# A change to a kernel

A Trainium2 kernel in Tile for eight cores. Each change is traced through the code before it is run; then its result is given, and at the end why.

## The inputs

From the reference program:

~~~python
D_MODEL = 1024
BATCH = 1
SEQ = 2048
DEPTH = 1
D_MIX = 2 * D_MODEL
HEAD_DIM = 64
A_WIDTH = D_MIX // 4
A_HEADS = A_WIDTH // HEAD_DIM
B_WIDTH = D_MIX // 4
B_HEADS = B_WIDTH // HEAD_DIM
C_WIDTH = D_MIX // 2
C_HEADS = C_WIDTH // HEAD_DIM
CONV_A_WIDTH = 31
GMLP_CHUNK = 128
SSM_STATE = 128
SSM_GROUPS = 2
SSM_CONV = 4
SSD_CHUNK = 128
D_CONV_C = C_WIDTH + 2 * SSM_GROUPS * SSM_STATE
D_IN_PROJ = 2 * A_WIDTH + 2 * B_WIDTH + C_WIDTH + D_CONV_C + C_HEADS
D_FF = 4 * D_MODEL
EPS = 1e-5
kernel_name = "hybrid_conv_gmlp_ssd_trunk"
_first_inputs = setup_float32
_narrow_inputs = setup_float32
~~~

The reference program's inputs, by name, type and shape, before any split over the cores:

~~~text
x: bfloat16 [1, 2048, 1024]
norm1_g: bfloat16 [1, 1024]
w_in: bfloat16 [1, 1024, 4624]
conv_a_w: bfloat16 [1, 31, 512]
conv_a_b: bfloat16 [1, 512]
ln_a_g: bfloat16 [1, 512]
ln_a_b: bfloat16 [1, 512]
ln_b_g: bfloat16 [1, 512]
ln_b_b: bfloat16 [1, 512]
w_spatial: bfloat16 [1, 8, 128, 128]
b_spatial: bfloat16 [1, 8, 128]
conv_c_w: bfloat16 [1, 4, 1536]
conv_c_b: bfloat16 [1, 1536]
dt_bias: bfloat16 [1, 16]
a_log: bfloat16 [1, 16]
d_skip: bfloat16 [1, 16]
norm_c_g: bfloat16 [1, 1024]
w_out: bfloat16 [1, 2048, 1024]
norm2_g: bfloat16 [1, 1024]
w_ff1: bfloat16 [1, 1024, 4096]
w_ff2: bfloat16 [1, 4096, 1024]
final_g: bfloat16 [1024]
~~~

## The kernel

This version passes the check below. Parts that the changes do not touch are left out, as marked.

~~~python
import concourse.bass as bass
from concourse import mybir
from concourse.libnrt import PhysicalAddress, get_dma_mask_from_physical, logical_to_physical_core_id
from contextlib import ExitStack
AF = mybir.ActivationFunctionType
ALU = mybir.AluOpType
AX = mybir.AxisListType
BF = mybir.dt.bfloat16
F32 = mybir.dt.float32
EPS = 1e-5
P = 128
HALO = 4
TOK = 256
NT = HALO + TOK
AH = 32
NA = AH + TOK
LNEXP = "natural_log_exp_and_others"
def input_shard_spec():
    return {}
def kernel(tc, ins, outs):
    nc = tc.nc
    out = outs[0]
    x = ins["x"]
    w_in, w_out, w1, w2 = ins["w_in"], ins["w_out"], ins["w_ff1"], ins["w_ff2"]
    ALL = [list(range(8))]
    def bc(ap, n):
        return ap.unsqueeze(2).to_broadcast([ap.shape[0], ap.shape[1], n])
    h64 = lambda ap: ap.rearrange("p (h d) -> p h d", d=64)
    f2 = lambda ap: ap.rearrange("p a b -> p (a b)")
    with ExitStack() as st:
        st.enter_context(tc.manual_schedule())
        cst = st.enter_context(tc.sbuf_pool(name="cst", bufs=1))
        wp = st.enter_context(tc.sbuf_pool(name="wp", bufs=1))
        ps = st.enter_context(tc.psum_pool(name="ps", bufs=1))
        drm = st.enter_context(tc.tile_pool(name="drm", bufs=1, space=bass.MemoryType.DRAM))
        midst = ExitStack()
        mid = midst.enter_context(tc.sbuf_pool(name="mid", bufs=1))
        def wtile():
            return wp.tile([P, 4096], BF, name="wring", tag="w", bufs=6)
        def psum(dt=F32, w=512):
            return ps.tile([P, w], dt, name="pst", tag="ps", bufs=4)
        def pacc(dt=F32, w=512):
            return ps.tile([P, w], dt, name="pac", tag="acc", bufs=4)
        nc.scalar.preload_act_table_set(LNEXP)
        wx = [wtile().rearrange("p (k c) -> p k c", k=8)]
        def load_wx0(k0, k1, c0):
            nc.sync.dma_start(out=wx[0][:, k0:k1, c0 : c0 + 256],
                              in_=w_in[0, k0 * P : k1 * P, 4096 + c0 : 4096 + c0 + 256].rearrange("(k p) c -> p k c", p=P))
        load_wx0(0, 4, 0)
        psp, pact = nc.sync.partition_id(), nc.scalar.partition_id()
        xt = mid.tile([P, 2, 1024], BF, name="xt", tag="b4k", bufs=2)
        xh = cst.tile([HALO, 1024], BF, name="xh")
        rg = cst.tile([8, P], BF, name="rg")
# ... lines 54 to 56 left out
        nc.sync.dma_start(out=xh[:], in_=x[0, bass.ds(((psp + 7) % 8) * TOK + (TOK - HALO), HALO), :])
        def load_win(c0, ncol, eng=nc.sync, parts=1):
            t = wtile()
            v = t[:, : 8 * ncol].rearrange("p (k c) -> p k c", k=8)
            n = ncol // parts
            for i in range(parts):
                eng.dma_start(out=v[:, :, i * n : (i + 1) * n],
                              in_=w_in[0, :, c0 + i * n : c0 + (i + 1) * n].rearrange("(k p) c -> p k c", p=P))
            return v
        def load_rows(w, r0, kn):
            t = wtile()
            v = t[:].rearrange("p (k c) -> p k c", k=kn)
            nc.sync.dma_start(out=v, in_=w[0, r0 : r0 + kn * P, :].rearrange("(k p) c -> p k c", p=P))
            return v
        rb = cst.tile([88, P], BF, name="rb")
        nc.vector.memset(rb[0:8, :], 0.0)
        rc = cst.tile([16, 4, 32], BF, name="rc")
        ra = cst.tile([P, 4, 32], BF, name="ra")
        def vec_rows(r0, ap, n, eng=None):
            (eng or nc.gpsimd).dma_start(out=rb[r0 : r0 + n, :], in_=ap.rearrange("(t p) -> t p", p=P))
        nc.gpsimd.dma_start(out=rb[40:88, :], in_=ins["conv_c_w"][0, :, :].rearrange("k (t p) -> (k t) p", p=P))
# ... lines 78 to 86 left out
        wdt = cst.tile([P, 8, 16], BF, name="wdt")
        nc.sync.dma_start(out=wdt[:], in_=w_in[0, :, 4608:4624].rearrange("(k p) c -> p k c", p=P))
        wx.append(load_win(3072, 512))
        wx.append(load_win(3072 + 512, 512))
        wag = [None, None]
        wag[1] = load_win(512, 512)
        ident = cst.tile([P, P], BF, name="ident")
        nc.gpsimd.memset(ident[:], 0.0)
        nc.gpsimd.affine_select(out=ident[:], in_=ident[:], compare_op=ALU.not_equal, fill=1.0, base=0,
                                pattern=[[-1, P]], channel_multiplier=1)
        sm16 = cst.tile([P, 3, 16], BF, name="sm16")
        for i, n in enumerate(("dt_bias", "a_log", "d_skip")):
            nc.gpsimd.dma_start(out=sm16[:, i, :], in_=ins[n][0, :].partition_broadcast(P))
        oneb = cst.tile([P, P], BF, name="oneb")
        nc.vector.memset(oneb[:], 1.0)
        epst = cst.tile([P, 1], F32, name="epst")
        nc.vector.memset(epst[:], EPS)
        ss = cst.tile([P, 4], F32, name="ss")
        nc.vector.memset(ss[:], 1.0)
        onef = cst.tile([P, P], F32, name="onef")
        nc.vector.memset(onef[:], 1.0)
        rtab = cst.tile([P, 16], F32, name="rtab")
        nc.vector.memset(rtab[:, 0:8], 1.0)
        nc.vector.memset(rtab[:, 8:16], 0.0)
        upf = cst.tile([P, P], F32, name="upf")
        nc.gpsimd.affine_select(out=upf[:], in_=onef[:], compare_op=ALU.is_ge, fill=0.0, base=0,
                                pattern=[[1, P]], channel_multiplier=-1)
        mneg = cst.tile([P, P], BF, name="mneg")
# ... lines 115 to 118 left out
        bxs = mid.tile([P, 1024], BF, name="bxs", tag="xnh2")
        nc.gpsimd.dma_start(out=bxs[:], in_=ins["conv_c_b"][0, 0:1024].partition_broadcast(P))
        blk = cst.tile([P, P], BF, name="blk")
# ... lines 122 to 124 left out
        dsel = cst.tile([P, 16], BF, name="dsel")
# ... lines 126 to 129 left out
        dmask = mid.tile([P, 16, P], BF, name="dmask", tag="dmask")
        nc.gpsimd.tensor_copy(dmask[:], bc(dsel[:], P))
        rmask = cst.tile([P, 8], F32, name="rmask")
# ... lines 133 to 139 left out
        xn = mid.tile([P, 2, 1024], BF, name="xn", tag="b4k", bufs=2)
        xnh = mid.tile([HALO, 1024], BF, name="xnh", tag="xnh")
        rstd = cst.tile([P, 3], F32, name="rstd")
# ... lines 143 to 147 left out
        g1 = cst.tile([P, 8], F32, name="g1")
        nc.vector.tensor_copy(g1[:], ptg1[:, :8])
        hT = mid.tile([P, 8, NT], BF, name="hT", tag="hT")
        hS = mid.tile([P, 8, NT], BF, name="hS")
        xT = cst.tile([P, 8, TOK], BF, name="xT")
# ... lines 153 to 160 left out
        dg = cst.tile([P, NT], F32, name="dg")
        for k in range(8):
            src, g = pts[k // 2][:, (k % 2) * NT : (k % 2 + 1) * NT], g1[:, k : k + 1]
            nc.vector.tensor_scalar(hT[:, k, :], src, g, None, op0=ALU.mult)
        for c in range(2):
            nc.vector.tensor_scalar(dg[:, HALO + c * P : HALO + (c + 1) * P], ident[:], rstd[:, c : c + 1], None, op0=ALU.mult)
        nc.vector.tensor_scalar(dg[0:HALO, 0:HALO], ident[0:HALO, 0:HALO], rstd[0:HALO, 2:3], rmask[0:HALO, 0:1],
                                op0=ALU.mult, op1=ALU.mult)
        acp = mid.tile([P, 2, P], BF, name="acp")
        nc.vector.memset(acp[:], 0.0)
        Tc = mid.tile([P, 2, P], BF, name="Tc")
        Wc = mid.tile([P, 2, P], BF, name="Wc")
        nc.vector.memset(Tc[64:128], 1.0)
        nc.vector.memset(Wc[0:64], 1.0)
        xb = mid.tile([P, 12, 260], BF, name="xb", tag="xb")
        xs = mid.tile([P, 2, 1024], BF, name="xs", tag="hT")
        btc = mid.tile([P, 2, 256], BF, name="btc")
        bct = mid.tile([P, 4, TOK], BF, name="bct")
        def proj_xbc(t, mid_=None):
            pp = psum()
            src, ks = (hT, (0, 1, 2, 3, 4, 5, 6, 7)) if t < 5 else (hS, (4, 5, 6, 7, 0, 1, 2, 3))
            for n, k in enumerate(ks):
                if n == (6 if t == 6 else 4) and mid_:
                    mid_()
                nc.tensor.matmul(pp[:, 0:260], lhsT=wx[t // 4][:, k, (t % 4) * P : (t % 4 + 1) * P],
                                 rhs=src[:, k, HALO - 4 : NT], start=(n == 0), stop=(n == 7))
            if t != 2:
                proj_evac(t, pp)
            return pp
        def proj_evac(t, pp):
            if t >= 5:
                (nc.vector.tensor_copy if t == 11 else nc.scalar.copy)(xb[:, (t + 8) % 12, :], pp[:, 0:260])
                return
            nc.vector.tensor_tensor(xb[:, (t + 8) % 12, :], pp[:, 0:260], rB[:, HALO - 4 : NT], ALU.mult)
        def conv_tc(dst, c, t0, n, mid_=None):
            pp = psum()
            for i in range(n):
                if i == 2 and mid_:
                    mid_()
                for j in range(4):
                    nc.tensor.matmul(pp[:, i * P : (i + 1) * P], lhsT=xb[:, t0 + i, 1 + j + c * P : 1 + j + (c + 1) * P],
                                     rhs=dgc[:, t0 + i, j, :], start=(i == 0 and j == 0), stop=(j == 3), skip_group_check=True)
            nc.vector.tensor_tensor(pp[:], pp[:], bxs[:, t0 * P : (t0 + n) * P], ALU.add)
            nc.scalar.activation(dst, pp[:, : n * P], AF.Silu)
# ... lines 205 to 208 left out
        for k in range(8):
            for t, pp in enumerate((pp0, pp1)):
                nc.tensor.matmul(pp[:, 0:260], lhsT=wx[0][:, k, t * P : (t + 1) * P], rhs=hT[:, k, HALO - 4 : NT],
                                 start=(k == 0), stop=(k == 7))
        pp2, prb = None, psum()
        def row_scales():
            nc.tensor.matmul(prb[:, 0:HALO], lhsT=onef[0:HALO, :], rhs=dg[0:HALO, 0:HALO], start=True, stop=False,
                             skip_group_check=True)
            nc.tensor.matmul(prb[:, HALO:NT], lhsT=onef[:], rhs=dg[:, HALO:NT], start=False, stop=True, skip_group_check=True)
        pp2 = proj_xbc(2, row_scales)
        rB = cst.tile([P, NT], F32, name="rB")
# ... lines 220 to 223 left out
        def scale_h(eng, k):
            eng.tensor_tensor(hS[:, k], hT[:, k], rB[:].unsqueeze(1).to_broadcast([P, k.stop - k.start, NT]), ALU.mult)
        scale_h(nc.gpsimd, slice(4, 8))
        i32 = cst.tile([P, 32], BF, name="i32")
# ... lines 228 to 239 left out
        pv = cst.tile([P, 88], F32, name="pv")
# ... lines 241 to 244 left out
        wcc = cst.tile([P, 16], BF, name="wcc")
# ... lines 246 to 249 left out
        dgp = mid.tile([P, 16, 32], BF, name="dgp")
        nc.gpsimd.tensor_tensor(dgp[:], bc(wcc[:], 32), i32[:].unsqueeze(1).to_broadcast([P, 16, 32]), ALU.mult)
        dgc = mid.tile([P, 8, 4, P], BF, name="dgc", tag="dgc")
        def conv_diag(t):
            nc.gpsimd.affine_select(out=dgc[:, t, :, :], in_=wc[:, :, t : t + 1].to_broadcast([P, 4, P]),
                                    compare_op=ALU.is_equal, fill=0.0, base=0, pattern=[[0, 4], [-1, P]],
                                    channel_multiplier=1)
        for t in range(2):
            conv_diag(t)
        negA = cst.tile([P, 16], F32, name="negA")
        nc.scalar.activation(negA[:], sm16[:, 1, :], AF.Exp)
        dtr = cst.tile([P, 2, 16], F32, name="dtr")
# ... lines 262 to 264 left out
        dte = cst.tile([P, 2, 16], F32, name="dte")
# ... lines 266 to 269 left out
        dt = cst.tile([P, 2, 16], F32, name="dt")
        nc.vector.scalar_tensor_tensor(out=dt[:], in0=dtr[:], scalar=0.0, in1=dte[:], op0=ALU.max, op1=ALU.add)
        dta = cst.tile([P, 2, 16], F32, name="dta")
# ... lines 273 to 275 left out
        xb4 = mid.tile([P, 16, TOK], BF, name="xb4", tag="big")
# ... lines 277 to 282 left out
        pa = psum()
        nc.tensor.matmul(pa[:, 0:32], lhsT=upf[:], rhs=f2(dta[:]), start=True, stop=True)
        nc.tensor.matmul(pa[:, 32:64], lhsT=onef[:], rhs=f2(dta[:]), start=True, stop=True)
        acs = cst.tile([P, 4, 16], F32, name="acs")
        nc.vector.tensor_copy(f2(acs[:]), pa[:, 0:64])
        a01 = acs[:, 0:2, :]
        nc.vector.tensor_copy(acp[:, :, 0:16], a01)
        ar = cst.tile([P, 2, 16], F32, name="ar")
        nc.vector.tensor_sub(ar[:], a01, acp[:, :, 0:16])
        nc.vector.tensor_copy(acp[:, :, 16:32], ar[:])
        nc.vector.tensor_sub(acp[:, :, 32:48], ar[:], acp[:, :, 16:32])
        nc.vector.tensor_scalar(acp[:, :, 64:112], acp[:, :, 0:48], -1.0, None, op0=ALU.mult)
        tot1p = cst.tile([1, 16], F32, name="tot1p")
        nc.vector.tensor_add(tot1p[:], acs[0:1, 2, :], acs[0:1, 3, :])
        ea = cst.tile([P, 4, 16], F32, name="ea")
        nc.scalar.activation(ea[:], acs[:], AF.Exp)
        wS = cst.tile([P, 2, 16], F32, name="wS")
        nc.vector.tensor_sub(wS[:], acs[:, 2:4, :], acs[:, 0:2, :])
        nc.scalar.activation(wS[:], wS[:], AF.Exp)
        totg = cst.tile([1, 8, 16], F32, name="totg")
        with tc.collective(replica_groups=ALL, shared_outs=[totg[:]], sems=1) as cc:
            (recv,) = cc.sems
            inc = cc.remote_dma_broadcast_einops(totg[:], tot1p[:], remote_sem=recv, repeat="R p f -> S p R f")
            cc.wait_inc(recv, inc, acquire=[totg[:]])
        caw = ins["conv_a_w"][0, :, :]
        for s in range(4):
            n = 8 if s < 3 else 7
            nc.gpsimd.dma_start(out=ra[0 : 16 * n, s, :], in_=caw[s : 4 * n - 3 + s : 4, :].rearrange("m (t c) -> m t c", c=32))
        for t in range(2, 8):
            conv_diag(t)
        proj_xbc(5)
        pr = psum(BF, 1024)
        def prt():
            for c in range(2):
                nc.tensor.transpose(pr[:, c * P : (c + 1) * P], acp[:, c, :], ident[:])
            nc.vector.tensor_copy(f2(Tc[0:64]), pr[0:64, 0:256])
            nc.vector.tensor_copy(f2(Wc[64:128]), pr[64:128, 0:256])
        pp6 = proj_xbc(6, prt)
        Rc = []
        for c in range(2):
            r = mid.tile([P, 16, P], BF, name="Rc", tag="Rc", bufs=2)
            nc.vector.tensor_tensor(r[:], Tc[:, c : c + 1, :].to_broadcast([P, 16, P]), dmask[:], ALU.mult)
            Rc.append(r)
        nc.vector.tensor_mul(wS[:], wS[:], dt[:])
        eab = cst.tile([P, 2, 16], BF, name="eab")
        nc.vector.tensor_copy(eab[:], ea[:, 2:4, :])
        wSb = cst.tile([P, 2, 16], BF, name="wSb")
        nc.vector.tensor_copy(wSb[:], wS[:])
        M = [mid.tile([P, 16, P], BF, name="L", tag="L", bufs=2) for _ in range(2)]
        def decay(c, b):
            pl = pacc()
            hs = slice(4 * b, 4 * b + 4)
            p4 = pl[:].rearrange("p (h l) -> p h l", h=4)
            nc.tensor.matmul(p4, lhsT=Wc[:, c, :], rhs=Rc[c][:, hs, :], start=True, stop=True)
            nc.vector.scalar_tensor_tensor(out=p4, in0=p4, scalar=0.0, in1=mneg[:].unsqueeze(1).to_broadcast([P, 4, P]),
                                           op0=ALU.min, op1=ALU.add)
            nc.scalar.activation(f2(M[c][:, hs, :]), pl[:], AF.Exp)
        proj_xbc(7)
        proj_xbc(8)
        decay(0, 0)
        decay(0, 1)
        wag[0] = load_win(0, 512)
        wz = [load_win(2048, 512), load_win(2048 + 512, 512)]
        proj_xbc(9)
        decay(0, 2)
        decay(0, 3)
        proj_xbc(10)
        decay(1, 0)
        decay(1, 1)
        ptg = psum()
        nc.tensor.matmul(ptg[:, 0:128], lhsT=onef[0:1, :], rhs=totg[:].rearrange("p r h -> p (r h)"), start=True, stop=True)
        mt = cst.tile([P, 8, 16], F32, name="mt")
        nc.vector.tensor_tensor(mt[:], ptg[:, 0:128].rearrange("p (r h) -> p r h", r=8), bc(rmask[:], 16), ALU.mult)
        cf = cst.tile([P, 7, 16], F32, name="cf")
        nc.gpsimd.tensor_copy(cf[:, 6, :], mt[:, 7, :])
        for q in range(5, -1, -1):
            nc.gpsimd.tensor_add(cf[:, q, :], cf[:, q + 1, :], mt[:, q + 1, :])
        xx2 = mid.tile([P, 2, 2, 1024], BF, name="xx2")
        xdt, xsd = xx2[:, 0], xx2[:, 1]
        wsp = mid.tile([P, 8, P], BF, name="wsp")
        nc.gpsimd.dma_start(out=wsp[:], in_=ins["w_spatial"][0, :, :, :].rearrange("h t s -> t h s"))
        bsp = cst.tile([8, P], BF, name="bsp")
        nc.gpsimd.dma_start(out=bsp[:], in_=ins["b_spatial"][0, :, :])
        lbgb = mid.tile([P, 2, 512], BF, name="lbgb")
        nc.gpsimd.dma_start(out=lbgb[:, 0, :], in_=ins["ln_b_g"][0, :].partition_broadcast(P))
        nc.gpsimd.dma_start(out=lbgb[:, 1, :], in_=ins["ln_b_b"][0, :].partition_broadcast(P))
        fg = cst.tile([P, 1024], BF, name="fg")
        nc.gpsimd.dma_start(out=fg[:], in_=ins["final_g"][:].partition_broadcast(P))
        dh = lambda ap: ap.rearrange("p (d h) -> p d h", h=8)
        def bch(ap, n):
            return ap.unsqueeze(1).to_broadcast([P, n, 8])
        xw = [mid.tile([P, 1024], BF, name="xw", tag="xw", bufs=2) for _ in range(2)]
        def xs_conv(g, c, mid_=None):
            sl = slice(g * 512, (g + 1) * 512)
            conv_tc(xs[:, c, sl], c, 4 * g, 4, mid_)
        def xs_weigh(g, c):
            sl = slice(g * 512, (g + 1) * 512)
            nc.vector.tensor_tensor(dh(xw[c][:, sl]), xs[:, c, sl].rearrange("p (h d) -> p d h", d=64),
                                    bch(wSb[:, c, g * 8 : (g + 1) * 8], 64), ALU.mult)
        cfb = cst.tile([P, 7, 16], BF, name="cfb")
        def tail_decays():
            decay(1, 2)
            decay(1, 3)
            nc.scalar.activation(cf[:], cf[:], AF.Exp)
            nc.gpsimd.tensor_tensor(cfb[:], cf[:], bc(rmask[:, 0:7], 16), ALU.mult)
            nc.scalar.preload_act_table_set("silu_and_others")
        wa = cst.tile([P, 8, 16], BF, name="wa")
        pt = psum(BF, 1024)
        nc.tensor.transpose(pt[:, :P], f2(ra[:]), ident[:])
        nc.vector.tensor_scalar(f2(wa[:]), pt[:, :P], 0.5, None, op0=ALU.mult)
        xs_conv(0, 0, tail_decays)
        for t in range(4):
            if t == 2:
                proj_xbc(11)
            pp = pacc()
            for i in range(4):
                nc.tensor.matmul(pp[32 * i : 32 * i + 32, :TOK], lhsT=dgp[:, 4 * t + i, :], rhs=xb4[:, 4 * t + i, :],
                                 start=True, stop=True, skip_group_check=True, tile_position=(0, 32 * i))
            nc.scalar.activation(bct[:, t, :], pp[:, :TOK], AF.Silu, bias=ccb[:, t : t + 1])
        xs_weigh(0, 0)
        xs_conv(0, 1)
        th = {}
        gps = {}
        def agate(t, ks=range(8)):
            if ks[0] == 0:
                gps[t] = psum()
            for k in ks:
                nc.tensor.matmul(gps[t][:, :TOK], lhsT=wag[1][:, k, t * P : (t + 1) * P], rhs=hS[:, k, HALO:NT],
                                 start=(k == 0), stop=(k == 7))
            if ks[-1] == 7:
                th[t] = mid.tile([P, TOK], F32, name="th", tag="th", bufs=2)
                nc.scalar.activation(th[t][:], gps[t][:, :TOK], AF.Tanh, scale=0.5)
        agate(0)
        xs_conv(1, 0)
        xs_weigh(0, 1)
        pt = psum(BF, 1024)
        for c in range(2):
            for g in range(2):
                nc.tensor.transpose(pt[:, (2 * c + g) * P : (2 * c + g + 1) * P], bct[:, g, c * P : (c + 1) * P], ident[:])
        nc.vector.tensor_copy(f2(btc[:]), pt[:, 0:512])
        xs_conv(1, 1)
        xs_weigh(1, 0)
        xs_weigh(1, 1)
        dga = mid.tile([P, 8, 16, 32], BF, name="dga")
        def dga_part(m):
            nc.gpsimd.tensor_tensor(dga[:, m : m + 2].rearrange("p m t c -> p (m t) c"),
                                    bc(wa[:, m : m + 2, :].rearrange("p m t -> p (m t)").unsqueeze(2).rearrange("p a b -> p (a b)"), 32),
                                    i32[:].unsqueeze(1).to_broadcast([P, 32, 32]), ALU.mult)
        for m in range(0, 4, 2):
            dga_part(m)
        Sx = mid.tile([P, 1024], BF, name="Sx", tag="xnh")
        S0 = mid.tile([P, 1024], BF, name="S0")
        cbs = []
        s0e = mid.tile([P, 1024], F32, name="s0e", tag="f4k", bufs=2)
        for g in range(2):
            sl = slice(g * 512, (g + 1) * 512)
            agate(1, range(4 * g, 4 * g + 4))
            for c in range(2):
                pS = pacc()
                nc.tensor.matmul(pS[:], lhsT=btc[:, c, g * P : (g + 1) * P], rhs=xw[c][:, sl], start=True, stop=True)
                if c == 0:
                    nc.scalar.copy(S0[:, sl], pS[:])
                    nc.vector.tensor_tensor(dh(s0e[:, sl]), dh(pS[:]), bch(ea[:, 3, g * 8 : (g + 1) * 8], 64), ALU.mult)
                else:
                    nc.vector.tensor_tensor(Sx[:, sl], pS[:], s0e[:, sl], ALU.add)
            if g == 0:
                for c in range(2):
                    pp = psum()
                    for gg in range(2):
                        nc.tensor.matmul(pp[:, gg * P : (gg + 1) * P], lhsT=bct[:, gg, c * P : (c + 1) * P],
                                         rhs=bct[:, 2 + gg, c * P : (c + 1) * P], start=True, stop=True)
                    cb = mid.tile([P, 2, P], BF, name="cb", tag="cb", bufs=2)
                    nc.scalar.copy(f2(cb[:]), pp[:, 0:256])
                    cbs.append(cb)
        def mdecay(c, g):
            nc.vector.tensor_tensor(M[c][:, g * 8 : (g + 1) * 8, :], M[c][:, g * 8 : (g + 1) * 8, :],
                                    cbs[c][:, g : g + 1, :].to_broadcast([P, 8, P]), ALU.mult)
        wuv = [None, None]
        ha = mid.tile([P, 4, NA + 1], BF, name="ha")
        nc.gpsimd.memset(ha[:, :, NA : NA + 1], 0.0)
        hal = mid.tile([P, 4, AH], BF, name="hal")
        hag = mid.tile([P, 8, 4 * AH], BF, name="hag")
        tS = mid.tile([P, 7, 1024], BF, name="tS", tag="dgc")
        def scaled(eng, q):
            for g in range(2):
                sl = slice(g * 512, (g + 1) * 512)
                eng.tensor_tensor(dh(tS[:, q, sl]), dh(Sall[:, q, sl]), bch(cfb[:, q, g * 8 : (g + 1) * 8], 64), ALU.mult)
        Sall = mid.tile([P, 8, 1024], BF, name="Sall", tag="big")
        with tc.collective(replica_groups=ALL, shared_outs=[Sall[:], hag[:]], sems=2) as cc:
            recv, recv2 = cc.sems
            inc = cc.remote_dma_broadcast_einops(Sall[:], Sx[:], remote_sem=recv, repeat="R p f -> S p R f")
            dga_part(4)
            dga_part(6)
            for t in range(4):
                if t > 1:
                    agate(t)
                pv_ = psum()
                for k in range(8):
                    nc.tensor.matmul(pv_[:, :TOK], lhsT=wag[0][:, k, t * P : (t + 1) * P], rhs=hS[:, k, HALO:NT],
                                     start=(k == 0), stop=(k == 7))
                if t > 1:
                    wuv[3 - t] = load_win((1536, 1024)[t - 2], 512, nc.scalar)
                nc.vector.scalar_tensor_tensor(out=ha[:, t, AH:NA], in0=th[t][:], scalar=1.0, in1=pv_[:, :TOK],
                                               op0=ALU.add, op1=ALU.mult)
                mdecay(t // 2, t % 2)
            nc.vector.tensor_copy(hal[:], ha[:, :, TOK:NA])
            inc2 = cc.remote_dma_broadcast_einops(hag[:], f2(hal[:]), remote_sem=recv2, repeat="R p f -> S p R f")
            nc.gpsimd.tensor_tensor(h64(xdt[:, 0, :]), h64(xs[:, 0, :]), bc(dt[:, 0, :], 64), ALU.mult)
            cc.wait_inc(recv, inc, acquire=[Sall[:]])
            scaled(nc.gpsimd, 5)
            cc.wait_inc(recv2, inc2, acquire=[hag[:]])
        scaled(nc.gpsimd, 6)
        ha4 = mid.tile([P, 16, 284], BF, name="ha4", tag="xb")
        for c in range(2):
            nc.gpsimd.tensor_tensor(h64(xsd[:, c, :]), h64(xs[:, c, :]), bc(sm16[:, 2, :], 64), ALU.mult)
            if c == 0:
                nc.gpsimd.tensor_tensor(h64(xdt[:, 1, :]), h64(xs[:, 1, :]), bc(dt[:, 1, :], 64), ALU.mult)
        for q in range(5):
            scaled(nc.vector, q)
            if q == 3:
                nc.vector.tensor_scalar(ha[:, :, 0:AH], hag[:, bass.ds((nc.vector.partition_id() + 7) % 8, 1), :],
                                        rmask[:, 0:1], None, op0=ALU.mult)
        nc.vector.tensor_add(tS[:, 0:2, :], tS[:, 0:2, :], tS[:, 2:4, :])
        nc.vector.tensor_add(tS[:, 0:2, :], tS[:, 0:2, :], tS[:, 4:6, :])
        nc.vector.tensor_add(tS[:, 0, :], tS[:, 0, :], tS[:, 1, :])
        prev = mid.tile([P, 2, 1024], BF, name="prev", tag="b4k", bufs=2)
        nc.vector.tensor_add(prev[:, 0, :], tS[:, 0, :], tS[:, 6, :])
        for g in range(2):
            sl = slice(g * 512, (g + 1) * 512)
            nc.vector.tensor_tensor(dh(prev[:, 1, sl]), dh(prev[:, 0, sl]), bch(eab[:, 0, g * 8 : (g + 1) * 8], 64), ALU.mult)
        nc.vector.tensor_add(prev[:, 1, :], prev[:, 1, :], S0[:])
        for i in range(4):
            for s in range(4):
                nc.sync.dma_start(
                    out=ha4[32 * s : 32 * s + 32].rearrange("p (t i) x -> p i t x", i=4)[:, i],
                    in_=ha[32 * i : 32 * i + 32, :, 2 + s : 2 + s + 284])
        woc = [None] * 4
        for i in (1, 0, 2, 3):
            woc[i] = load_rows(w_out, 512 * i, 4)
        w1c = [load_rows_cols(wtile, nc, w1, i) for i in range(5)]
        zs = mid.tile([P, 2, 1024], BF, name="zs", tag="b4k", bufs=2)
        wspT = mid.tile([P, 8, P], BF, name="wspT", tag="xnh")
        for n in range(2):
            for c in range(2):
                if n * c:
                    pt = psum(BF, 1024)
                    for h in range(8):
                        nc.tensor.transpose(pt[:, h * P : (h + 1) * P], wsp[:, h, :], ident[:])
                    nc.vector.tensor_tensor(wspT[:], pt[:].rearrange("p (h t) -> p h t", h=8),
                                            upf[:].unsqueeze(1).to_broadcast([P, 8, P]), ALU.mult)
                pp = psum()
                for k in range(8):
                    nc.tensor.matmul(pp[:], lhsT=hS[:, k, HALO + c * P : HALO + (c + 1) * P], rhs=wz[n][:, k, :],
                                     start=(k == 0), stop=(k == 7))
                nc.scalar.activation(zs[:, c, n * 512 : (n + 1) * 512], pp[:], AF.Silu)
        nc.scalar.preload_act_table_set("gelu_and_others")
        yT = cst.tile([P, 16, TOK], BF, name="yT")
        ssc = cst.tile([P, 4], F32, name="ssc")
        ycn = mid.tile([P, 2, 1024], BF, name="ycn", tag="Rc", bufs=2)
        yv = mid.tile([P, 2, 1024], BF, name="yv", tag="Rc", bufs=2)
        def ssd_out(c, g):
            sl = slice(g * 512, (g + 1) * 512)
            pdg = psum()
            for h in range(8):
                hh = g * 8 + h
                nc.tensor.matmul(pdg[:, h * 64 : (h + 1) * 64], lhsT=M[c][:, hh, :], rhs=xdt[:, c, hh * 64 : (hh + 1) * 64],
                                 start=(h == 0), stop=True, skip_group_check=True)
            po = psum()
            nc.tensor.matmul(po[:], lhsT=bct[:, 2 + g, c * P : (c + 1) * P], rhs=prev[:, c, sl], start=True, stop=True)
            t1 = mid.tile([P, 512], F32, name="t1", tag="dmask")
            nc.vector.tensor_tensor(h64(t1[:]), po[:].rearrange("p (d h) -> p h d", h=8),
                                    bc(ea[:, c, g * 8 : (g + 1) * 8], 64), ALU.mult)
            nc.vector.tensor_tensor(yv[:, c, sl], t1[:], pdg[:], ALU.add)
            nc.vector.tensor_tensor(yv[:, c, sl], yv[:, c, sl], zs[:, c, sl], ALU.mult)
        def ssd_skip(c, g):
            sl = slice(g * 512, (g + 1) * 512)
            nc.gpsimd.tensor_tensor(yv[:, c, sl], yv[:, c, sl], xsd[:, c, sl], ALU.add)
        def ssd_skip_z(c, g):
            sl = slice(g * 512, (g + 1) * 512)
            nc.gpsimd.tensor_tensor(xsd[:, c, sl], xsd[:, c, sl], zs[:, c, sl], ALU.mult)
        for c in range(2):
            for g in range(2):
                ssd_skip_z(c, g)
        def ssd_sq(c, g):
            sl = slice(g * 512, (g + 1) * 512)
            nc.scalar.activation(ycn[:, c, sl], yv[:, c, sl], AF.Square, accum_out=ssc[:, 2 * c + g : 2 * c + g + 1])
        def ssd_norm(c):
            nc.scalar.activation(ssc[:, 2 * c : 2 * c + 2], ssc[:, 2 * c : 2 * c + 2], AF.Ln, bias=epst[:], scale=1.0 / 512)
            nc.scalar.activation(ssc[:, 2 * c : 2 * c + 2], ssc[:, 2 * c : 2 * c + 2], AF.Exp, scale=-0.5)
            for g in range(2):
                sl = slice(g * 512, (g + 1) * 512)
                nc.vector.tensor_scalar(ycn[:, c, sl], yv[:, c, sl], ssc[:, 2 * c + g : 2 * c + g + 1], None, op0=ALU.mult)
        esel = cst.tile([8, 4, P], BF, name="esel")
        nc.gpsimd.affine_select(out=esel[:], in_=oneb[0:8, 0:1].unsqueeze(2).to_broadcast([8, 4, P]),
                                compare_op=ALU.is_ge, fill=0.0, base=0, pattern=[[128, 4], [1, P]],
                                channel_multiplier=-64)
        nc.gpsimd.affine_select(out=esel[:], in_=esel[:], compare_op=ALU.is_ge, fill=0.0, base=63,
                                pattern=[[-128, 4], [-1, P]], channel_multiplier=64)
        cmb = cst.tile([P, P], BF, name="cmb")
        nc.gpsimd.tensor_tensor(cmb[:], ident[:], blk[:], ALU.subtract)
        cabb = cst.tile([P, 4], BF, name="cabb")
        nc.gpsimd.tensor_copy(cabb[:], cab)
        vg = mid.tile([P, 2, 512], BF, name="vg")
        st8 = cst.tile([P, 4, 2, 8], F32, name="st8")
        vr = lambda ap: ap.rearrange("p (d h) -> p h d", h=8)
        vsq = mid.tile([P, 2, 512], BF, name="vsq", tag="xw", bufs=2)
        for c in range(2):
            pp = psum()
            for k in range(8):
                nc.tensor.matmul(pp[:], lhsT=hS[:, k, HALO + c * P : HALO + (c + 1) * P], rhs=wuv[1][:, k, :],
                                 start=(k == 0), stop=(k == 7))
            nc.scalar.activation(vg[:, c, :].rearrange("p (d h) -> p h d", h=8), pp[:].rearrange("p (h d) -> p h d", d=64), AF.Gelu)
            nc.scalar.activation(vsq[:, c, :], vg[:, c, :], AF.Square)
            if c == 1:
                ssd_out(0, 0)
            nc.vector.tensor_reduce(st8[:, 0, c], vr(vg[:, c, :]), AX.X, ALU.add)
            nc.vector.tensor_reduce(st8[:, 1, c], vr(vsq[:, c, :]), AX.X, ALU.add)
        ug = mid.tile([P, 4, TOK], BF, name="ug")
        def uproj(t):
            pp = psum()
            for k in range(8):
                nc.tensor.matmul(pp[:, :TOK], lhsT=wuv[0][:, k, t * P : (t + 1) * P], rhs=hS[:, k, HALO:NT],
                                 start=(k == 0), stop=(k == 7))
            nc.scalar.activation(ug[:, t, :], pp[:, :TOK], AF.Gelu)
        uproj(0)
        uproj(1)
        nc.vector.tensor_scalar(st8[:, 0], st8[:, 0], 1.0 / 64, None, op0=ALU.mult)
        nc.vector.tensor_mul(st8[:, 2], st8[:, 0], st8[:, 0])
        nc.vector.scalar_tensor_tensor(out=st8[:, 2], in0=st8[:, 1], scalar=1.0 / 64, in1=st8[:, 2],
                                       op0=ALU.mult, op1=ALU.subtract)
        nc.vector.tensor_scalar(st8[:, 2], st8[:, 2], 0.0, None, op0=ALU.max)
        for c in range(2):
            nc.vector.tensor_tensor(dh(vg[:, c, :]), dh(vg[:, c, :]), bch(st8[:, 0, c], 64), ALU.subtract)
        for c in range(2):
            nc.gpsimd.tensor_tensor(dh(vg[:, c, :]), dh(vg[:, c, :]), lbgb[:, 0, :].rearrange("p (h d) -> p d h", d=64), ALU.mult)
        ssd_out(0, 1)
        uproj(2)
        uproj(3)
        nc.scalar.preload_act_table_set(LNEXP)
        nc.scalar.activation(st8[:, 3], st8[:, 2], AF.Ln, bias=epst[:])
        nc.scalar.activation(st8[:, 3], st8[:, 3], AF.Exp, scale=-0.5)
        pb = psum()
        nc.tensor.matmul(pb[:, 0:4], lhsT=cmb[:], rhs=cabb[:], start=True, stop=True)
        cabc = cst.tile([P, 4], F32, name="cabc")
        nc.vector.tensor_copy(cabc[:], pb[:, 0:4])
        ssd_skip(0, 0)
        ssd_skip(0, 1)
        pcs = mid.tile([P, 4, TOK], BF, name="pcs")
        pc = [pacc() for _ in range(4)]
        for t in range(4):
            for m in range(8):
                for i in range(4):
                    nc.tensor.matmul(pc[t][32 * i : 32 * i + 32, 0:TOK], lhsT=dga[:, m, 4 * t + i, :],
                                     rhs=ha4[:, 4 * t + i, 4 * m : 4 * m + TOK], start=(m == 0), stop=(m == 7),
                                     skip_group_check=True, tile_position=(0, 32 * i))
            nc.scalar.copy(pcs[:, t, :], pc[t][:, 0:TOK])
            if t == 1:
                for c in range(2):
                    nc.vector.tensor_tensor(dh(vg[:, c, :]), dh(vg[:, c, :]), bch(st8[:, 3, c], 64), ALU.mult)
                ssd_out(1, 0)
                ssd_skip(1, 0)
        sqa = mid.tile([P, 4, TOK], BF, name="sqa", tag="xw", bufs=2)
        rsa = mid.tile([P, 4, TOK], F32, name="rsa", tag="f4k", bufs=2)
        ca = mid.tile([P, 4, TOK], F32, name="ca", tag="f4k", bufs=2)
        pcc = [None, None]
        def comb(t2):
            pcc[t2] = psum()
            nc.tensor.matmul(pcc[t2][:], lhsT=cmb[:], rhs=f2(pcs[:, 2 * t2 : 2 * t2 + 2, :]), start=True, stop=True)
            for tt in range(2):
                t = 2 * t2 + tt
                nc.scalar.activation(sqa[:, t, :], pcc[t2][:, tt * TOK : (tt + 1) * TOK], AF.Square, bias=cabc[:, t : t + 1])
        pvv = [pacc() for _ in range(2)]
        def cstat(t2):
            sl = slice(2 * t2, 2 * t2 + 2)
            nc.tensor.matmul(pvv[t2][:], lhsT=blk[:], rhs=f2(sqa[:, sl, :]), start=True, stop=True)
            nc.scalar.activation(f2(rsa[:, sl, :]), pvv[t2][:], AF.Ln, bias=epst[:])
            nc.scalar.activation(f2(rsa[:, sl, :]), f2(rsa[:, sl, :]), AF.Exp, scale=-0.5)
            for tt in range(2):
                t = 2 * t2 + tt
                nc.vector.scalar_tensor_tensor(out=ca[:, t, :], in0=pcc[t2][:, tt * TOK : (tt + 1) * TOK],
                                               scalar=cabc[:, t : t + 1], in1=rsa[:, t, :], op0=ALU.add, op1=ALU.mult)
        def gmix(jj):
            pp = psum()
            for j2 in range(2):
                j = 2 * jj + j2
                nc.tensor.matmul(pp[:, j2 * TOK : (j2 + 1) * TOK].rearrange("p (c t) -> p c t", c=2), lhsT=esel[:, j, :],
                                 rhs=bsp[:].unsqueeze(1).to_broadcast([8, 2, P]), start=(j2 == 0), stop=False,
                                 skip_group_check=True)
            for j2 in range(2):
                j = 2 * jj + j2
                for hh in range(2):
                    h = 2 * j + hh
                    nc.tensor.matmul(pp[hh * 64 : (hh + 1) * 64, j2 * TOK : (j2 + 1) * TOK].rearrange("p (c t) -> p c t", c=2),
                                     lhsT=lbgb[:, 1, h * 64 : (h + 1) * 64],
                                     rhs=wspT[:, h : h + 1, :].to_broadcast([P, 2, P]), start=False, stop=False,
                                     skip_group_check=True)
                    for c in range(2):
                        nc.tensor.matmul(pp[hh * 64 : (hh + 1) * 64, j2 * TOK + c * P : j2 * TOK + (c + 1) * P],
                                         lhsT=dh(vg[:, c, :])[:, :, h], rhs=wspT[:, h, :], start=False,
                                         stop=True, skip_group_check=True)
            nc.vector.tensor_tensor(f2(yT[:, 4 + 2 * jj : 6 + 2 * jj, :]), f2(ug[:, 2 * jj : 2 * jj + 2, :]), pp[:], ALU.mult)
        gmix(0)
        gmix(1)
        ssd_sq(0, 0)
        ssd_sq(0, 1)
        ssd_norm(0)
        ssd_sq(1, 0)
        comb(0)
        comb(1)
        ssd_out(1, 1)
        ssd_skip(1, 1)
        pos = [pacc() for _ in range(4)]
        def oreg(d):
            return pos[d // 2][:, (d % 2) * TOK : (d % 2 + 1) * TOK]
        def oproj(kt, ds=range(8), first=False, last=False):
            for d in ds:
                nc.tensor.matmul(oreg(d), lhsT=woc[kt // 4][:, kt % 4, d * P : (d + 1) * P], rhs=yT[:, kt, :],
                                 start=(first and d % 2 == 0), stop=last, skip_group_check=True)
        oproj(4, range(4), True)
        cstat(0)
        oproj(5, range(4))
        cstat(1)
        ssd_sq(1, 1)
        ssd_norm(1)
        nc.scalar.preload_act_table_set("silu_and_others")
        for t in range(4):
            nc.scalar.activation(yT[:, t, :], ca[:, t, :], AF.Silu, bias=lab[:, t : t + 1], scale=lag[:, t : t + 1])
        nc.scalar.preload_act_table_set(LNEXP)
        for kt in range(6, 8):
            oproj(kt, range(4))
        for kt in range(4, 7):
            oproj(kt, range(4, 8), kt == 4)
        pts2 = [psum(BF, 1024) for _ in range(2)]
        for c in range(2):
            if c:
                oproj(7, (4, 5))
            for t in range(8):
                i = t % 4
                nc.tensor.transpose(pts2[t // 4][:, i * TOK + c * P : i * TOK + (c + 1) * P],
                                    ycn[:, c, t * P : (t + 1) * P], ident[:])
        oproj(7, (6, 7))
        for tt in range(2):
            for i in range(4):
                t = 4 * tt + i
                nc.vector.tensor_scalar(yT[:, 8 + t, :], pts2[tt][:, i * TOK : (i + 1) * TOK], ncg[:, t : t + 1], None, op0=ALU.mult)
        for kt in range(8, 16):
            oproj(kt)
        midst.close()
        late = st.enter_context(tc.sbuf_pool(name="late", bufs=1, reuse_waits="tile"))
        x1T = late.tile([P, 8, TOK], BF, name="x1T")
        h2T = late.tile([P, 8, TOK], BF, name="h2T")
        sq2 = late.tile([P, 8, TOK], BF, name="sq2")
        for dp in range(4):
            for d in (2 * dp, 2 * dp + 1):
                for kt in range(4):
                    oproj(kt, (d,), last=(kt == 3))
            for d in (2 * dp, 2 * dp + 1):
                nc.vector.tensor_tensor(x1T[:, d, :], oreg(d), xT[:, d, :], ALU.add)
                if d % 2:
                    nc.vector.tensor_scalar(h2T[:, d, :], x1T[:, d, :], g2[:, d : d + 1], None, op0=ALU.mult)
                else:
                    nc.scalar.activation(h2T[:, d, :], x1T[:, d, :], AF.Copy, scale=g2[:, d : d + 1])
        w2c = []
        for i in range(4):
            t = late.tile([P, 4, 1024], BF, name=f"w2l{i}")
            nc.sync.dma_start(out=t[:], in_=w2[0, 512 * i : 512 * i + 512, :].rearrange("(k p) c -> p k c", p=P))
            w2c.append(t)
        w1c += [load_rows_cols(wtile, nc, w1, i) for i in range(5, 8)]
        w2c += [load_rows(w2, 512 * i, 4) for i in range(4, 8)]
        rT = late.tile([P, 32, TOK], BF, name="rT")
        x1c = late.tile([P, 1024], BF, name="x1c")
        x1q = [late.tile([P, 8 * w], BF, name=f"x1q{w}", tag=f"x1q{w}", bufs=2) for w in (64, 32, 32)]
        r2 = cst.tile([P, 2], F32, name="r2")
        r2q = cst.tile([P, 3], F32, name="r2q")
        r2d = cst.tile([P, 3], F32, name="r2d")
        pieces = ((0, 64), (64, 32), (96, 32))
        pairs, fgq, sel = {}, {}, []
        for w in sorted({w for _, w in pieces}):
            pairs[w] = late.tile([P, P], F32, name=f"pairs{w}")
# ... lines 762 to 766 left out
            fgq[w] = late.tile([P, cw], BF, name=f"fgq{w}")
# ... lines 768 to 770 left out
        for j, (off, w) in enumerate(pieces):
            sl_ = late.tile([P, P], BF, name=f"sel{j}")
# ... lines 773 to 778 left out
        def ff1(pp, f, ks):
            for k in ks:
                nc.tensor.matmul(pp[:, :TOK], lhsT=w1c[f // 4][:, k, (f % 4) * P : (f % 4 + 1) * P], rhs=h2T[:, k, :],
                                 start=(k == 0), stop=(k == 7))
        head = [psum() for _ in range(3)]
        for f in range(3):
            ff1(head[f], f, range(6))
        for f in range(32):
            pp = head[f] if f < 3 else psum()
            ff1(pp, f, range(6, 8) if f < 3 else range(8))
            rl = late.tile([P, TOK], F32, name="rl", tag="rl", bufs=3)
# ... lines 790 to 793 left out
            if f == 10:
# ... lines 795 to 801 left out
                r2p = late.tile([P, 3], BF, name="r2p")
# ... lines 803 to 825 left out
        gat = [late.tile([P, 7, n], BF, name=f"gat{i}") for i, n in enumerate([1024] + [8 * w for _, w in pieces])]
        for g in gat:
            nc.gpsimd.memset(g[:], 0.0)
        s3 = late.tile([P, 8], F32, name="s3")
        r3 = late.tile([P, 8], F32, name="r3")
        cc = st.enter_context(tc.collective(replica_groups=ALL, shared_outs=[g[:] for g in gat], sems=len(gat)))
        def send(i, fo):
            for arm in tc.SwitchCoreId([mybir.EngineType.Pool]):
                send_rows(cc, cc.sems[i], arm, gat[i], fo)
        x2 = late.tile([P, 1024], F32, name="x2")
        xg = late.tile([P, 1024], F32, name="xg")
        fo = late.tile([P, 1024], BF, name="fo")
# ... lines 838 to 850 left out
        nc.scalar.activation(fo[:, 0:512], xg[:, 0:512], AF.Copy, scale=r3[:, 0:1])
        nc.vector.tensor_scalar(fo[:, 512:1024], xg[:, 512:1024], r3[:, 0:1], None, op0=ALU.mult)
        send(0, fo)
        nc.scalar.dma_start(out=out[0, 0:P, :], in_=fo[:])
        nc.sync.dma_start(out=out[0, TOK:, :].rearrange("(r c p) d -> c p r d", r=7, c=2)[0], in_=gat[0][:])
        def norm_send(j, xq, fq):
# ... lines 857 to 861 left out
            nc.scalar.activation(r3[:, 1 + j : 2 + j], r3[:, 1 + j : 2 + j], AF.Exp, scale=-0.5)
            nc.vector.tensor_scalar(fq[:], xq[:], r3[:, 1 + j : 2 + j], None, op0=ALU.mult)
            send(1 + j, fq)
            rows = out[0, :, :].rearrange("(r b t) (n d) -> b n t r d", r=8, t=w, n=P // w)[(P + off) // w]
# ... lines 866 to 868 left out
            for n in range(P // w):
                eng = (nc.sync, nc.scalar, nc.gpsimd, nc.sync)[n] if end else nc.sync
                eng.dma_start(out=rows[n][:, 1:8, :], in_=gat[1 + j][w * n : w * n + w, :, :])
        last = None
        for j, (off, w) in enumerate(pieces):
            cw = 8 * w
# ... lines 875 to 882 left out
            xq = late.tile([P, cw], F32, name=f"xq{w}", tag=f"xq{w}", bufs=2)
            fq = late.tile([P, cw], BF, name=f"fq{w}", tag=f"fq{w}", bufs=2)
# ... lines 885 to 891 left out
def send_rows(cc, sem, arm, gat, src):
    rank = arm.logical % 8
    base = arm.logical - rank
    def phys(r):
        return logical_to_physical_core_id(base + r, arm.node_id_4, trn_type="TRN2")
# ... lines 897 to 900 left out
    else:
        to = PhysicalAddress.from_phys(phys(0), node_id=arm.node_id_4)
        cc.remote_dma(gat[:, rank - 1, :], src[:], remote_sem=sem, pid=to.pnc, routing_id=to.rid,
                      dma_engine_mask=mask[rank])
def load_rows_cols(wtile, nc, w, i):
    t = wtile()
    v = t[:].rearrange("p (k c) -> p k c", k=8)
    nc.sync.dma_start(out=v, in_=w[0, :, i * 512 : (i + 1) * 512].rearrange("(k p) c -> p k c", p=P))
    return v
~~~

## The check

Each version is built for the chip and then run in the instruction-level simulator with its race detector on. The run must end, and the outputs must be finite and agree with the reference within bounds. A version can fail by a data race, a semaphore race, a deadlock, NaN or inf, wrong values, a read of memory that it has not written, or a refusal by the build. The simulator fills memory that was never written with NaN and refuses most reads of bytes that still belong to an earlier tile. Tile gives a tile its slot at its first write; tiles of one tag take their slots in the order in which the code first writes them, while other ready work may be reordered; a deadlock over slots is found when the kernel is built.

## Change 1, to the kernel above

~~~diff
--- before.py
+++ after.py
@@ -480,8 +480,6 @@
                 for k in range(8):
                     nc.tensor.matmul(pv_[:, :TOK], lhsT=wag[0][:, k, t * P : (t + 1) * P], rhs=hS[:, k, HALO:NT],
                                      start=(k == 0), stop=(k == 7))
-                if t > 1:
-                    wuv[3 - t] = load_win((1536, 1024)[t - 2], 512, nc.scalar)
                 nc.vector.scalar_tensor_tensor(out=ha[:, t, AH:NA], in0=th[t][:], scalar=1.0, in1=pv_[:, :TOK],
                                                op0=ALU.add, op1=ALU.mult)
                 mdecay(t // 2, t % 2)
@@ -516,10 +514,6 @@
                 nc.sync.dma_start(
                     out=ha4[32 * s : 32 * s + 32].rearrange("p (t i) x -> p i t x", i=4)[:, i],
                     in_=ha[32 * i : 32 * i + 32, :, 2 + s : 2 + s + 284])
-        woc = [None] * 4
-        for i in (1, 0, 2, 3):
-            woc[i] = load_rows(w_out, 512 * i, 4)
-        w1c = [load_rows_cols(wtile, nc, w1, i) for i in range(5)]
         zs = mid.tile([P, 2, 1024], BF, name="zs", tag="b4k", bufs=2)
         wspT = mid.tile([P, 8, P], BF, name="wspT", tag="xnh")
         for n in range(2):
@@ -535,7 +529,13 @@
                     nc.tensor.matmul(pp[:], lhsT=hS[:, k, HALO + c * P : HALO + (c + 1) * P], rhs=wz[n][:, k, :],
                                      start=(k == 0), stop=(k == 7))
                 nc.scalar.activation(zs[:, c, n * 512 : (n + 1) * 512], pp[:], AF.Silu)
+                if n == 0:
+                    wuv[1 - c] = load_win((1536, 1024)[c], 512, nc.scalar)
         nc.scalar.preload_act_table_set("gelu_and_others")
+        woc = [None] * 4
+        for i in (1, 0, 2, 3):
+            woc[i] = load_rows(w_out, 512 * i, 4)
+        w1c = [load_rows_cols(wtile, nc, w1, i) for i in range(5)]
         yT = cst.tile([P, 16, TOK], BF, name="yT")
         ssc = cst.tile([P, 4], F32, name="ssc")
         ycn = mid.tile([P, 2, 1024], BF, name="ycn", tag="Rc", bufs=2)
~~~

### Trace

1. The hunks, in order:
 - Hunk 1 removes `if t > 1: wuv[3 - t] = load_win((1536, 1024)[t - 2], 512, nc.scalar)` from the second collective's `t` loop. It touches two tiles of tag `w` (pool `wp`, `bufs=6`), DMAs on the ACT queue and columns of `w_in`.
 - Hunk 2 removes, ahead of the `zs` loop, `woc` (four `load_rows`) and `w1c` (five `load_rows_cols`): nine tiles of tag `w`, on the SP queue.
 - Hunk 3 adds `if n == 0: wuv[1 - c] = load_win((1536, 1024)[c], 512, nc.scalar)` after each `zs` activation, and re-adds the `woc`/`w1c` block after `preload_act_table_set("gelu_and_others")`.
 - No PSUM tile, shape or explicit semaphore is altered.

2. Indices of `wuv`. Before, t=2 gave `wuv[1]` from column 1536 and t=3 gave `wuv[0]` from 1024. Now n=0,c=0 gives `wuv[1]` from 1536 and n=0,c=1 gives `wuv[0]` from 1024. At n=1 nothing loads. Does the loop's `n` or `c` leak into the loader? `load_win` sets its own local `n = ncol // parts`, here 512, and returns `v` of shape [P, 8, 512]. Same contents under the same names.

3. Are they written before the first read? `wuv[1]` is first read by `rhs=wuv[1][:, k, :]` in the `vg` loop, and `wuv[0]` by `uproj(0)`. Both stand after the `zs` loop in the code, and Tile orders those matmuls behind the DMA's completion. Between the old place and the new one, the printed lines hold no reader of `wuv`.

4. Order of first writes in tag `w`. Printed allocations, up to the end of the moved block: `wx[0]`, `wx[1]`, `wx[2]`, `wag[1]`, `wag[0]`, `wz[0]`, `wz[1]`, then `wuv[1]`, `wuv[0]`, then `woc[1]`, `woc[0]`, `woc[2]`, `woc[3]`, then `w1c[0..4]`. Both blocks moved later together, so `wuv` still precedes `woc`, and the sequence is identical. Walked over the six slots: `wx0..wx2` in 0–2, `wag1` 3, `wag0` 4, `wz0` 5, `wz1` 0, `wuv1` 1, `wuv0` 2, `woc1` 3, `woc0` 4, `woc2` 5, `woc3` 0, `w1c0` 1, `w1c1` 2, `w1c2` 3, `w1c3` 5, `w1c4` 0.

5. Can the moved ACT loads block ACT for ever? `wuv1` follows `wx[1]`, whose readers are `proj_xbc(4..7)`. `wuv0` follows `wx[2]`, read by `proj_xbc(8..11)`; the last is called in the `dgp` loop at t == 2. These matmuls come before the `zs` loop, and none needs an ACT instruction placed after the new DMA. The wait at c=0 is therefore met before the second `zs` activation has to issue.

6. `woc` slots. `wag[1]` is last read by `agate(3)` and `wag[0]` by the `pv_` matmuls at t=3, both in the collective block. `wz[0]` and `wz[1]` are last read in the `zs` loop, at n=0 and n=1, now ahead of the `woc` code. Thus the wait of `woc[2]` and `woc[3]` is on instructions already written, where it formerly pointed forward in the code.

7. `w1c` slots. `w1c0` waits for `wuv[1]`'s `vg` matmuls, `w1c1` for `uproj(0..3)`, and `w1c2..4` for `oproj` over kt 4–7, 8–11 and 12–15. All follow the loads in code, so SP stalls there. Does anything those readers need sit behind the stall on SP? `ha4`'s sixteen DMAs precede `woc` in the code, and all four `woc` loads precede `w1c`. The next SP work printed is `w2c` in pool `late`, needed only by the second FF stage. No cycle arises.

8. What leaves with the removed places? No explicit wait sat in either block. `cc.wait_inc(recv, inc, acquire=[Sall[:]])` and the `recv2` wait remain, as do `ha` and `hal`. The loads touch neither `Sall` nor `hag`, so leaving the collective block removes no ordering of theirs.

9. Engine legality: `nc.scalar.dma_start` with equal BF dtypes, no cast; the Trainium skill's DMA page ties casts and accumulates to GpSimd and lets ACT issue plain copies. The destination is SBUF. Two queues now carry loads at nearby times; that page says queues are unordered, but the destinations are different live tiles, and slot reuse waits on completions.

10. Remaining names: `woc` is first used in `oproj(4, ...)`, and `w1c` in `w1c +=` and `ff1`, all after the new place. Tags `b4k` (`zs`) and `xnh` (`wspT`) keep their write order. Space does not grow.

11. No fault was found. The riskiest new access is the ACT-queue load of `wuv[0]` at n=0,c=1 into a reused slot; it is closed by `proj_xbc(11)`, which ends `wx[2]`'s use earlier, and by `uproj` reading later. The forecast is a pass with timing changed only.

Verdict before the run: it passes the check (chance of passing: 94 in 100).

### Result

The version passed the check.

## Why change 1 passed

A near version deadlocked:

~~~text
concourse.bass_interp.DeadlockException: Deadlock detected!
Tile wring_909 (needed by I-910, InstDMACopy from kernel.py::908) is waiting for a slot of tag 'w' of pool 'wp' (bufs=6); all of that tag's slots are held by wring_897, wring_899, wring_901, wring_903, wring_905, wring_907.
If the tiles on a line above must be live at the same time, raise bufs= for their tag or give some of them another tag.
Core 0, ins I-912, InstDMACopy from kernel.py::908 deadlocked waiting for instruction I-910, InstDMACopy from kernel.py::908 to start in instruction I-912
[cut]
~~~

From that version to this one:

~~~diff
--- before.py
+++ after.py
@@ -515,8 +515,4 @@
                     out=ha4[32 * s : 32 * s + 32].rearrange("p (t i) x -> p i t x", i=4)[:, i],
                     in_=ha[32 * i : 32 * i + 32, :, 2 + s : 2 + s + 284])
-        woc = [None] * 4
-        for i in (1, 0, 2, 3):
-            woc[i] = load_rows(w_out, 512 * i, 4)
-        w1c = [load_rows_cols(wtile, nc, w1, i) for i in range(5)]
         zs = mid.tile([P, 2, 1024], BF, name="zs", tag="b4k", bufs=2)
         wspT = mid.tile([P, 8, P], BF, name="wspT", tag="xnh")
@@ -537,4 +533,8 @@
                     wuv[1 - c] = load_win((1536, 1024)[c], 512, nc.scalar)
         nc.scalar.preload_act_table_set("gelu_and_others")
+        woc = [None] * 4
+        for i in (1, 0, 2, 3):
+            woc[i] = load_rows(w_out, 512 * i, 4)
+        w1c = [load_rows_cols(wtile, nc, w1, i) for i in range(5)]
         yT = cst.tile([P, 16, TOK], BF, name="yT")
         ssc = cst.tile([P, 4], F32, name="ssc")
~~~

Tile gives tag `w` slots at first write, in the order the code writes them, with `bufs=6` (the rule stated under The check). The place most easily broken is the order of `wuv` against `woc` and `w1c`. Here the `wuv[1 - c] = load_win(...)` line stands in the `zs` loop and the `woc`/`w1c` block follows `preload_act_table_set("gelu_and_others")`, so `wuv` takes slots first.

The near version kept that block ahead of the `zs` loop. Its message says `wring_909` waits while six tiles, `wring_897` to `wring_907`, hold every slot. The message gives only `kernel.py::908`; counted from the left-out markers, that line is the `dma_start` in `load_rows_cols`, so `wring_909` is a `w1c` tile. By code order the six are the four `woc` and `w1c[0..1]`, and `wring_909` is `w1c[2]`.

The cycle: `w1c[2]` needs a `woc` slot. Those are freed only by `oproj`, whose `yT` inputs come after `gmix`, which needs `vg` and so `wuv[1]`. `wuv` is first written after `w1c` in that code, so it gets no slot. I-912 waiting for I-910, both from `kernel.py::908`, fits successive `w1c` loads on one queue.

In this version `w1c[0]` and `w1c[1]` wait for the `wuv` readers and `w1c[2..4]` for `oproj`, and none of those readers needs a tile of the tag that is written later. In the kernel before the change the same block was protected by `wuv` loading earlier, in the collective loop.

On a chip. No chip run of this version is shown, and a pass in the simulator leaves that open.

The trace in hindsight. The forecast was right. Step 4 decided it, keeping `wuv` ahead of `woc`; step 7 then tested the `w1c` waits for a cycle. The order in step 4 recounts correctly: seven tiles, two `wuv`, four `woc`, five `w1c`. Step 11 named the `wuv[0]` load as riskiest; its slot wait was the smaller matter beside the order in step 4. Step 5 relies on `proj_xbc(4)`, whose call stands in left-out lines. The result settles for the build and simulator that no slot cycle arises.

To carry over. When loads that share a tag with few slots are moved, list the first writes in code order and check that no tile waits for a slot whose release depends on a tile of that tag written later.
